# A change to a kernel

A Trainium2 kernel in raw Bass. Each change is traced through the code before it is run; then its result is given, and at the end why.

## The inputs

From the reference program:

~~~python
D_MODEL = 1024
BATCH = 1
SEQ = 512
DEPTH = 2
HEAD_DIM = 64
N_HEADS = D_MODEL // HEAD_DIM
SB_HEADS = N_HEADS // 2
NSA_HEADS = N_HEADS - SB_HEADS
NSA_KV_GROUPS = 2
FOX_HEADS = N_HEADS
CMP_LEN = 32
CMP_STRIDE = 16
SEL_LEN = 64
SEL_TOP = 16
WINDOW = 512
N_BRANCH = 3
Q_BLOCK = 128
ROPE_THETA = 500000.0
ROT_DIM = HEAD_DIM // 4
D_FF = 256 * ((8 * D_MODEL // 3 + 255) // 256)
CONV_WIDTH = 3
NORM_EPS = 1e-6
N_EVEN = (DEPTH + 1) // 2
N_ODD = DEPTH // 2
SB_W = SB_HEADS * HEAD_DIM
NSA_QW = NSA_HEADS * HEAD_DIM
NSA_KVW = NSA_KV_GROUPS * HEAD_DIM
EVEN_SPLITS = (SB_W, SB_W, SB_W, NSA_QW) + (NSA_KVW,) * 6 + (NSA_HEADS * N_BRANCH,)
EVEN_IN = sum(EVEN_SPLITS)
FOX_W = FOX_HEADS * HEAD_DIM
ODD_SPLITS = (FOX_W, FOX_W, FOX_W, FOX_HEADS)
ODD_IN = sum(ODD_SPLITS)
DEPTH_2 = 1
CTX_LEN = 256
GRID_W = 64
NA_HEADS = 8
NA_WIDTH = NA_HEADS * HEAD_DIM
NA_WIN_ROWS = 8
NA_WIN_COLS = 16
GM_GROUPS = 8
GM_CHUNK = 128
GM_WIDTH = D_MODEL // 2
PEER_HEADS = 8
EPS = 1e-6
def setup_inputs(seed=0):
    out = dict(first_inputs(seed))
    for name, value in second_inputs(seed + 1).items():
        if name != "x":
            out[name + "_2"] = value
    return out
def setup_inputs(seed=0):
    import zlib
    import numpy as np
    out = dict(_drawn_inputs(seed))
    spreads = {}
    factors = {'attn_norm': 2.957,
     'ev_cmp_pos_k': 8.0,
     'ffn_conv_b': 3.838,
     'final_norm': 2.691,
     'ctx_2': 6.579,
     'c_ctx_2': 4.355,
     'ada_b_2': 3.747,
     'norm1_g_2': 8.0,
     'norm2_g_2': 192.842,
     'na_rpb_2': 200.0,
     'gm_ln_g_2': 64.0,
     'gm_bs_2': 34.594,
     'w_proj_a_2': 2.861,
     'final_g_2': 178.181}
    for name, (base, spread) in spreads.items():
        noise = np.random.default_rng([zlib.crc32(name.encode()), seed]).standard_normal(out[name].shape)
        drawn = base * np.exp(spread * noise) if base else spread * noise
        out[name] = jnp.asarray(drawn.astype(out[name].dtype))
    for name, factor in factors.items():
        out[name] = (out[name] * factor).astype(out[name].dtype)
    return out
~~~

## The kernel

This version passes the check below. Parts that the changes do not touch are left out, as marked.

~~~python
from contextlib import ExitStack, contextmanager
import numpy as np
import concourse.bass as bass
from concourse import mybir
F32 = mybir.dt.float32
F32R = mybir.dt.float32r
BF16 = mybir.dt.bfloat16
U32 = mybir.dt.uint32
ALU = mybir.AluOpType
ACT = mybir.ActivationFunctionType
AX = mybir.AxisListType
P = 128
D = 1024
KT = D // P
T = 512
TT = T // P
DH = 64
FF = 2816
FFT = FF // P
FFH = FFT // 2
N_CMP = 31
CMP_LEN = 32
CTX = 256
CTT = CTX // P
# ... lines 25 to 30 stand in the diff
NEG = -1e30
EPS = 1e-6
COLS = {}
_at = 0
for _name, _n in (("attn_norm", 16), ("ffn_norm", 16), ("final_norm", 8), ("norm1", 8), ("norm2", 8),
                  ("final_g", 8), ("conv_w", 2 * 3 * FFT), ("conv_b", 2 * FFT), ("b_f", 1), ("ada_b", N_ADA),
                  ("ln_g", 4), ("c", 16), ("pe_k", CMP_LEN), ("pe_v", CMP_LEN)):
    COLS[_name] = _at
    _at += _n
N_COLS = _at
TABS = {}
_at = 0
for _name, _n in (("cos", T), ("sin", T), ("cos_cmp", 32), ("sin_cmp", 32), ("perm", P), ("ident", P),
                  ("causal_neg", P), ("strict_t", P), ("tri", P), ("win_neg", DH), ("cmp_neg", TT * 32),
                  ("iota", P), ("iota16", 16)):
    TABS[_name] = _at
# ... lines 47 to 54 left out
class Program:
    def __init__(self, nc, deltas):
# ... lines 57 to 62 left out
        self.pe, self.dve, self.act, self.pool = (Counter(self, n) for n in ("pe_done", "dve_done", "act_done", "pool_done"))
    def needs(self, engine, *tickets):
        for t in tickets:
            if t is None:
                continue
            if isinstance(t, (list, tuple)):
                self.needs(engine, *t)
                continue
            assert t.loop is None or t.loop is self.loop, "a ticket of a loop that has ended"
            if t.value <= 0 and t.coef == 0:
                continue
            key = (engine.engine, t.sem, t.loop.name if t.loop else None)
            assert t.value > 0, "a wait on a register's value has to be positive from the first pass on"
            if self.waited.get(key, 0) >= t.value:
                continue
            self.waited[key] = t.value
            engine.wait_ge(t.sem, t.value + t.loop.i * t.coef if t.loop and t.coef else t.value)
# ... lines 80 to 84 left out
    def fori(self, name, n):
        start = [(c, c.n) for c in self.counters]
        deltas = self.deltas.get(name, {})
        self.waited = {}
        with self.nc.Fori(0, n) as i:
            self.loop = Loop(i, name, deltas)
            yield i
        self.found[name] = {c.name: c.n - s for c, s in start}
        self.loop = None
        self.waited = {}
        for c, s in start:
            c.n = s + n * (c.n - s)
    def delta(self, name):
        return self.loop.deltas.get(name, 0) if self.loop else 0
class Counter:
    def __init__(self, prog, name, step=1):
        self.prog, self.name, self.step, self.n = prog, name, step, 0
        self.sem = prog.stack.enter_context(prog.nc.semaphore(name))
        prog.counters.append(self)
    def did(self, ins):
        self.n += 1
        ins.then_inc(self.sem, self.step)
        return self.now()
    def now(self, back=0):
        p = self.prog
        return Ticket(self.sem, (self.n - back) * self.step, p.delta(self.name) * self.step, p.loop)
def run_together(*gens):
    live = [[g, k] for g, k in gens]
    while live:
        for entry in list(live):
            for _ in range(entry[1]):
                try:
                    next(entry[0])
                except StopIteration:
                    live.remove(entry)
                    break
def program(nc, io, deltas):
    pr = Program(nc, deltas)
    top = pr.stack
    needs, PE, DVE, AC, PO = pr.needs, pr.pe, pr.dve, pr.act, pr.pool
    te, ve, sc, gp, sy = nc.tensor, nc.vector, nc.scalar, nc.gpsimd, nc.sync
    def sb(stack, name, shape, dt=F32):
        return stack.enter_context(nc.sbuf_tensor(name, shape, dt))
    bank = [top.enter_context(nc.psum_tensor(f"bank{b}", [P, 512], F32)) for b in range(8)]
    lin = bank[0:2]
    s_bank, t_bank, o_bank, x_bank = bank[2:4], bank[4:6], bank[6], bank[7]
# ... lines 131 to 135 left out
    h_hi = sb(top, "h_hi", [P, KT, T], F32R)
    h_lo = sb(top, "h_lo", [P, KT, T], F32R)
# ... lines 138 to 143 left out
    hi_done = Counter(pr, "weights_hi")
    lo_done = Counter(pr, "weights_lo")
    used = Counter(pr, "weights_used")
    plan = [("w8", 11 + 12 + 8)]
    for _ in range(2):
        plan += [("w8", 22), ("w11", 8), ("w8", 22), ("w11", 8)]
        if _ == 0:
            plan += [("w8", 1 + 24 + 8)]
    plan += [("w8", 12 + 8 + 24 + 8 + 16 + 256)]
    n_units = sum(n for _, n in plan)
    def load_weights():
        unit, at = 0, {"w8": 0, "w11": 0}
        def fetch(src, k, unit_base, row, after):
            slot = (unit_base + k) % 2
            if after is not None:
                sy.wait_ge(lo_done.sem, after)
            n = io[src].shape[2]
            sy.dma_start(w_raw[slot][:, 0:n], io[src][row, :, :].rearrange("a p n -> p (a n)") if not isinstance(row, int)
                         else io[src][row]).then_inc(w_in[slot], 16)
        for src, n in plan:
            done = 0
            while done < n and unit < 2:
                fetch(src, 0, unit, at[src], None)
                unit, done, at[src] = unit + 1, done + 1, at[src] + 1
            pairs = (n - done) // 2
            if pairs > 1:
                with sy.Fori(0, pairs) as j:
                    for k in range(2):
                        fetch(src, k, unit, bass.ds(j * 2 + (at[src] + k), 1), j * 2 + (unit + k - 1))
                unit, done, at[src] = unit + 2 * pairs, done + 2 * pairs, at[src] + 2 * pairs
            while done < n:
                fetch(src, 0, unit, at[src], unit - 1)
                unit, done, at[src] = unit + 1, done + 1, at[src] + 1
    def split_weights(blocks=KT):
        u = lo_done.n
        if pr.loop is None and u >= n_units:
# ... lines 180 to 183 left out
        free = Ticket(used.sem, u - 1, d, pr.loop)
        needs(sc, arrived, free)
        hi = hi_done.did(sc.activation(w_hi[slot][:, 0:n], w_raw[slot][:, 0:n], ACT.Copy))
        needs(ve, arrived, free, hi)
        lo_done.did(ve.tensor_tensor(w_lo[slot][:, 0:n], w_raw[slot][:, 0:n], w_hi[slot][:, 0:n], ALU.subtract))
    lin_act = [Counter(pr, f"bank{b}_read_by_act") for b in range(2)]
    lin_dve = [Counter(pr, f"bank{b}_read_by_dve") for b in range(2)]
    def unit(b, groups, then=KT, before=()):
        u = used.n
        slot = u % 2
        split_weights(then)
        needs(te, Ticket(lo_done.sem, u + 1, pr.delta("weights_lo"), pr.loop), lin_act[b].now(), lin_dve[b].now(), *before)
        last = None
        for columns, blocks in groups:
            out = lin[b][:, columns] if isinstance(columns, slice) else columns
            for k, (w, hi, lo, *ready) in enumerate(blocks):
                needs(te, ready)
                wh, wl = w_hi[slot][:, w * P:(w + 1) * P], w_lo[slot][:, w * P:(w + 1) * P]
                te.matmul(out, wh, hi, start=(k == 0), stop=False)
                te.matmul(out, wh, lo, start=False, stop=False)
                last = te.matmul(out, wl, hi, start=False, stop=(k == len(blocks) - 1))
                if k % 2:
                    yield
        return used.did(last)
    def h_unit(b, **kw):
        return unit(b, [(slice(0, T), [(k, h_hi[:, k, :], h_lo[:, k, :], h_ready[k]) for k in range(KT)])], **kw)
    def now(gen):
        while True:
            try:
                next(gen)
            except StopIteration as e:
                return e.value
    def everything():
        return [c.now() for c in (PE, DVE, AC, PO, used, lo_done, hi_done, *lin_act, *lin_dve)]
# ... lines 218 to 223 left out
    def split(hi, lo, src, *before):
        needs(sc, *before)
        a = AC.did(sc.activation(hi, src, ACT.Copy))
        needs(ve, *before)
        needs(ve, a)
        return DVE.did(ve.tensor_tensor(lo, src, hi, ALU.subtract))
# ... lines 230 to 233 left out
    def dma_in(name, dst, src, engine=None):
        c = Counter(pr, name, 16)
        return c.did((engine or sc).dma_start(dst, src))
# ... lines 237 to 272 left out
    def column_sums(src, tiles, n, out, square, ready):
        freed = [None, None]
# ... lines 275 to 284 left out
    def norm(src, n, gain, shift, hi, lo, ready=None, have_squares=True):
# ... lines 286 to 310 left out
    ADA_STEP = 2
    ADA_STEPS = N_ADA // ADA_STEP // 2
    ADA_COLS = ADA_STEP * P
    def ada_units(st):
        silu = sb(st, "silu_c", [P, KT, 2])
        rows = sb(st, "ada_rows", [2, ADA_COLS])
# ... lines 317 to 324 left out
        def steps(i, start, stop, entry):
# ... lines 326 to 329 left out
            for k in range(start, stop):
# ... lines 331 to 348 left out
                at = i * (N_ADA // 2) + k * ADA_STEP
# ... lines 350 to 373 left out
    def to_natural(vT, v_nat, s, tiles, ready, freed, reader=None):
# ... lines 375 to 380 left out
    def softmax_rows(S, Pm, width, small, k, scale, ready, guard=False, gate=None):
# ... lines 382 to 411 left out
    def nsa_phase(st, o_hi, o_lo):
# ... lines 413 to 423 left out
        keys = [sb(st, f"k_branch{b}", [P, T]) for b in range(2)]
        vals = [sb(st, f"v_branch{b}", [P, TT, P]) for b in range(2)]
# ... lines 426 to 442 left out
        with ExitStack() as cs:
# ... lines 444 to 484 left out
            free = t_vc
            for b in range(2):
                needs(sc, free)
                free = rope(keys[b][:, :], raw[:, :], T, cos, sin, t_bank[0][:, :], project(raw[:, :]), None)
            for b in range(2):
                needs(sc, free)
                free = to_natural(raw, vals[b][:, :, :], t_bank[b][:, :], TT, project(raw[:, :]), None)
# ... lines 492 to 505 left out
        def head(hh, s, gate, entry):
            rows = slice(hh * DH, hh * DH + DH)
            S, Tb, sm = s_bank[hh], t_bank[hh], small[hh]
            last_pv = entry
            for i in range(TT):
                kw = (i + 1) * P
                ready = []
# ... lines 513 to 567 left out
    def stick_phase(st, o_hi, o_lo):
# ... lines 569 to 576 left out
        work = [[sb(st, f"sb_{nm}{hh}", [P, T]) for nm in ("t", "ls", "lk", "a")] for hh in range(2)]
        later = [sb(st, f"sb_later{hh}", [P, T]) for hh in range(2)]
        ready = [None, None]
# ... lines 580 to 582 left out
        def head(hh, s, entry):
            rows = slice(hh * DH, hh * DH + DH)
# ... lines 585 to 646 left out
    def ffn_phase(layer):
        with ExitStack() as st:
# ... lines 649 to 655 left out
            def hidden_tile(f, dst, then=KT):
# ... lines 657 to 659 left out
                before = [DVE.now(), AC.now()]
# ... lines 661 to 675 left out
            for half in range(2):
# ... lines 677 to 680 left out
                last = hidden_tile(half * FFH + FFH - 1, FFH - 1, then=FFH)
# ... lines 682 to 698 left out
    def fox_phase(st, o_hi, o_lo):
# ... lines 700 to 732 left out
        ready = [None, None]
        def project(s, entry):
            ready[s] = yield from project_pair((q, k, v, vT), s, entry)
        def head(hh, s, pick, entry):
            rows = slice(hh * DH, hh * DH + DH)
# ... lines 738 to 741 left out
            s_free, pt_free, t_free = list(entry), [None, None], list(entry)
            for i in range(TT):
# ... lines 744 to 755 left out
                s_free = [s_read]
# ... lines 757 to 790 left out
    NK = T + CTX
    NKT = NK // P
    def neighbour_phase(st, y_hi, y_lo):
# ... lines 794 to 811 left out
        bias_in = [Counter(pr, f"na_bias_in{s}", 16) for s in range(2)]
        main = (slice(0, T), [(kk, h_hi[:, kk, :], h_lo[:, kk, :], h_ready[kk]) for kk in range(KT)])
        ready, b_ready = [None, None], [None, None]
        xb_read = [None]
        def project(s, pair, entry):
            needs(sc, *entry)
            t = bias_in[s].did(sc.dma_start(bias[s][:, :, :], io["bias"][pair].rearrange("a p (d c) -> p (a d) c", c=DH)))
            for n, dst in enumerate((q[s], k[s], vT)):
                b = used.n % 2
                xb = x_bank[:, (n - 1) * CTX:n * CTX] if n else None
                more = [(xb, [(kk, hc_hi[:, kk, :], hc_lo[:, kk, :]) for kk in range(KT)])] if n else []
                a = yield from unit(b, [main] + more, before=[*entry, xb_read[0]])
                needs(sc, a)
                a = lin_act[b].did(sc.activation(dst[:, 0:T], lin[b][:, :], ACT.Copy))
                if n:
                    xb_read[0] = a = AC.did(sc.activation(dst[:, T:NK], xb, ACT.Copy))
                yield
            a1 = to_natural(vT, v[s][:, 0:TT, :], lin[b], TT, [a, lin_act[b].now()], None, lin_act[b])
            xb_read[0] = a2 = to_natural(vT[:, T:NK], v[s][:, TT:NKT, :], x_bank, CTT, a, None)
            yield
# ... lines 832 to 834 left out
            ready[s] = [a1, a2]
        def head(hh, s, entry):
            rows = slice(hh * DH, hh * DH + DH)
            S, Tb = s_bank[hh], t_bank[hh]
            last = list(entry)
            for i in range(TT):
                needs(te, ready[s], *last)
                lhs = q[s][rows, i * P:(i + 1) * P]
                te.matmul(S[:, :], lhs, k[s][rows, 0:T], start=True, stop=True)
                a = PE.did(te.matmul(Tb[:, 0:CTX], lhs, k[s][rows, T:NK], start=True, stop=True))
                yield
                needs(ve, a, b_ready[s], *last)
                e0 = 14 * hh + 6 - 2 * i
                c = DVE.did(ve.scalar_tensor_tensor(sc_sb[hh][:, 0:T], S[:, :], SCALE,
                                                    bias[s][:, e0:e0 + 8, :].rearrange("p d c -> p (d c)"), ALU.mult, ALU.add))
                needs(sc, a, *last)
                b = AC.did(sc.activation(sc_sb[hh][:, T:NK], Tb[:, 0:CTX], ACT.Copy, scale=SCALE))
                yield
                pd, _ = softmax_rows(sc_sb[hh][:, :], Pm[hh][:, :], NK, small[hh], 0, 1.0, [b, c])
                yield
                needs(te, pd, c, b)
                for j in range(TT):
# ... lines 857 to 859 left out
                a = PE.did(a)
                needs(sc, a, *last)
                AC.did(sc.activation(PT[hh][:, 0:TT, :], Tb[:, :].rearrange("p (j q) -> p j q", q=P), ACT.Copy))
                b = AC.did(sc.activation(PT[hh][:, TT:NKT, :], S[:, 0:CTX].rearrange("p (j q) -> p j q", q=P), ACT.Copy))
                yield
                needs(te, b)
                for j in range(NKT):
                    a = te.matmul(o_bank[rows, i * P:(i + 1) * P], v[s][:, j, rows], PT[hh][:, j, :], start=(j == 0), stop=(j == NKT - 1))
                last = [PE.did(a)]
                yield
        def pair_out(pair):
            return split(y_hi[:, pair, :], y_lo[:, pair, :], o_bank[:, :], PE.now())
        table_set("exp_and_others")
        with pr.fori("neighbour", 2) as i:
            entry = everything()
            ready[:], b_ready[:], xb_read[:] = [None, None], [None, None], [None]
            now(project(0, bass.ds(i * 2, 1), entry))
            run_together((head(0, 0, entry), 1), (head(1, 0, entry), 1), (project(1, bass.ds(i * 2 + 1, 1), [*entry, *everything()]), 1))
            t = pair_out(bass.ds(i * 2, 1))
            run_together((head(0, 1, [t]), 1), (head(1, 1, [t]), 1))
            pair_out(bass.ds(i * 2 + 1, 1))
        barrier()
    CT = 4
    def gating_phase(st, y_hi, y_lo):
        gv = sb(st, "gv", [P, CT, T])
        u = sb(st, "gu", [P, CT, T])
        vn = sb(st, "vn", [P, TT, CT * P])
        wsT = sb(st, "wsT", [P, 8, P])
        bs = sb(st, "bs", [P, CT, P])
        t_ws = dma_in("ws_in", wsT[:, :, :], io["ws"])
        t_bs = dma_in("bs_in", bs[:, :, :], io["bs"])
        table_set("gelu_apprx_tanh_and_others")
        for name, dst in (("gv", gv), ("gu", u)):
            with pr.fori(name, CT // 2) as i:
                for j in range(2):
                    t = now(h_unit(j))
                    needs(sc, t)
                    lin_act[j].did(sc.activation(dst[:, bass.ds(i * 2 + j, 1), :], lin[j][:, :], ACT.Gelu_apprx_tanh))
        barrier()
        with ExitStack() as s2:
            mean = sb(s2, "ln_mean", [P, T])
            s = column_sums(gv, CT, T, bank[2][:, :], False, None)
            needs(ve, s)
            a = DVE.did(ve.tensor_scalar(mean[:, :], bank[2][:, :], 1.0 / (CT * P), None, ALU.mult))
# ... lines 904 to 909 left out
            for k in range(CT):
                a = DVE.did(ve.scalar_tensor_tensor(gv[:, k, :], gv[:, k, :], col("ln_g", k), ny[:, :], ALU.mult, ALU.mult))
            for n in range(TT):
                b = t_bank[n % 2]
                needs(te, a, AC.now(1) if n >= 2 else None)
                for k in range(CT):
                    c = te.transpose(b[:, k * P:(k + 1) * P], gv[:, k, n * P:(n + 1) * P], ident[:, :])
                c = PE.did(c)
                needs(sc, c)
                t_vn = AC.did(sc.activation(vn[:, n, :], b[:, :], ACT.Copy))
            tmp = [sb(s2, f"mix{k}", [P, T]) for k in range(2)]
            done = [None, None]
            for k in range(CT):
                b = s_bank[k % 2]
                needs(te, t_vn, t_ws, r, done[k % 2])
                for g2 in range(2):
                    for n in range(TT):
                        c = te.matmul(b[g2 * DH:(g2 + 1) * DH, n * P:(n + 1) * P], vn[:, n, k * P + g2 * DH:k * P + (g2 + 1) * DH],
                                      wsT[:, 2 * k + g2, :], start=True, stop=True)
                c = PE.did(c)
                needs(ve, c, t_bs, done[k % 2])
                c = DVE.did(ve.tensor_tensor(tmp[k % 2][:, :].rearrange("p (n q) -> p n q", n=TT), b[:, :].rearrange("p (n q) -> p n q", n=TT),
                                             bs[:, k, :].unsqueeze(1).to_broadcast([P, TT, P]), ALU.add))
                needs(ve, c)
                c = DVE.did(ve.tensor_tensor(tmp[k % 2][:, :], tmp[k % 2][:, :], u[:, k, :], ALU.mult))
                done[k % 2] = split(y_hi[:, k, :], y_lo[:, k, :], tmp[k % 2][:, :], c)
            barrier()
    def merge_phase(st, a_hi, a_lo, b_hi, b_lo, m_hi, m_lo):
# ... lines 938 to 941 left out
        with pr.fori("merge", KT // 2) as i:
            free = [DVE.now(), AC.now()]
            for j in range(2):
                for dst in (ga, gb):
                    b = used.n % 2
                    t = now(h_unit(b))
                    needs(sc, t, *free)
                    s = lin_act[b].did(sc.activation(dst[:, :], lin[b][:, :], ACT.Sigmoid))
                b = used.n % 2
                t = now(unit(b, [(slice(0, T), [(k, a_hi[:, k, :], a_lo[:, k, :]) for k in range(CT)]),
                                 (x_bank[:, :], [(CT + k, b_hi[:, k, :], b_lo[:, k, :]) for k in range(CT)])], before=free))
                needs(ve, t, s, lin_act[0].now(), lin_act[1].now())
                c = lin_dve[b].did(ve.tensor_tensor(ga[:, :], lin[b][:, :], ga[:, :], ALU.mult))
                d = DVE.did(ve.tensor_tensor(gb[:, :], x_bank[:, :], gb[:, :], ALU.mult))
                needs(ve, c, d, *free)
                d = DVE.did(ve.tensor_tensor(m[:, :], ga[:, :], gb[:, :], ALU.add))
                dst = bass.ds(i * 2 + j, 1)
                free = [split(m_hi[:, dst, :], m_lo[:, dst, :], m[:, :], d)]
        barrier()
    mod_flat = mod[:, :, :].rearrange("p a c -> p (a c)")
    H8 = 8
# ... lines 963 to 1025 stand in the diff
        best = sb(st, "best", [P, H8, K16])
        pos = sb(st, "pos", [P, H8, K16], U32)
        part = sb(st, "part", [P, H8, K16], U32)
        partf = sb(st, "partf", [P, H8, K16])
        idxf = sb(st, "idxf", [P, H8, 2, K16])
# ... lines 1031 to 1047 stand in the diff
            needs(sc, c)
            b = AC.did(sc.activation(res[:, 0, :], res[:, 0, :], ACT.Exp))
            needs(ve, b)
            c = DVE.did(ve.tensor_reduce(rs[:, :], g3, AX.X, ALU.add))
            needs(ve, c)
# ... lines 1053 to 1058 stand in the diff
                else:
                    c = DVE.did(ve.tensor_scalar(part[:, :, :], pos[:, :, :], 15, None, ALU.bitwise_and))
                needs(ve, c)
                c = DVE.did(ve.tensor_copy(partf[:, :, :], part[:, :, :]))
                needs(ve, c)
                o3 = oh[:, :, :, :].rearrange("p h k a -> p (h k) a")
# ... lines 1065 to 1075 stand in the diff
            a = PE.did(a)
# ... lines 1077 to 1103 stand in the diff
                            b = PO.did(gp.tensor_scalar(B[grp][:, n, :], iota[:, :], j_now[:, k + n:k + n + 1], None, ALU.is_equal))
# ... lines 1105 to 1115 stand in the diff
                        c = te.matmul(banks[grp][:, n * P:(n + 1) * P], B[grp][:, n, :], A[grp][:, n, :], start=True, stop=True)
                    pe_t[grp] = PE.did(c)
# ... lines 1118 to 1125 stand in the diff
        af = [sb(st, f"af{j}", [P, T]) for j in range(2)]
        e_hi = sb(st, "e_hi", [P, KT, T], F32R)
# ... lines 1128 to 1167 stand in the diff
    for b in range(2):
        lin_dve[b].did(ve.memset(scaled_g[:, b, :], 0.0))
    split_weights()
    norm(x, T, gain_of("attn_norm"), None, h_hi, h_lo, t_x, False)
    even_phase()
    norm(x, T, gain_of("ffn_norm"), None, h_hi, h_lo)
    ffn_phase(0)
    norm(x, T, gain_of("attn_norm", KT), None, h_hi, h_lo)
    odd_phase()
    norm(x, T, gain_of("ffn_norm", KT), None, h_hi, h_lo)
    ffn_phase(1)
    norm_plain(gain_of("final_norm"), True)
    norm(x, T, lambda k: scaled_g[:, 0, k:k + 1], lambda k: mod[:, k, 0:1], h_hi, h_lo)
    with ExitStack() as st:
        ya = [sb(st, f"ya{p}", [P, CT, T], F32R) for p in range(2)]
        yb = [sb(st, f"yb{p}", [P, CT, T], F32R) for p in range(2)]
        with ExitStack() as s2:
            neighbour_phase(s2, *ya)
        with ExitStack() as s2:
            gating_phase(s2, *yb)
        with ExitStack() as s2:
            m_hi, m_lo = (sb(s2, f"m_part{p}", [P, KT, T], F32R) for p in range(2))
            merge_phase(s2, *ya, *yb, m_hi, m_lo)
            out_proj("out2", m_hi, m_lo, lambda n: mod_flat[:, bass.ds(n * 2 + 4 * KT, 1)])
            barrier()
    norm(x, T, lambda k: scaled_g[:, 2, k:k + 1], lambda k: mod[:, 3 * KT + k, 0:1], h_hi, h_lo)
    peer_phase()
    norm_plain(gain_of("final_g"), False)
    y_out = Counter(pr, "y_out", 16)
    needs(sc, everything())
    t = y_out.did(sc.dma_start(io["out"], x[:, :, :]))
    needs(sc, t)
    assert used.n == n_units == lo_done.n, (used.n, n_units, lo_done.n)
    pr.stack.close()
    return pr.found
def units_of(w, blocks=KT):
    k, n = w.shape
    return w.reshape(blocks, P, n // P, P).transpose(2, 1, 0, 3).reshape(n // P, P, blocks * P)
# ... lines 1206 to 1209 left out
def by_tile(v):
    return v.reshape(-1, P).T
def tables():
# ... lines 1213 to 1216 left out
    for c, s, pos in (("cos", "sin", np.arange(T)), ("cos_cmp", "sin_cmp", np.arange(N_CMP) * 16 + CMP_LEN - 1)):
        ang = (pos.astype(np.float32)[None, :] * inv[:, None]).astype(np.float32).astype(np.float64)
        cos, sin = np.ones((P, len(pos))), np.zeros((P, len(pos)))
        for base in (0, DH):
            for half in (0, 8):
                cos[base + half:base + half + 8] = np.cos(ang)
                sin[base + half:base + half + 8] = np.sin(ang)
# ... lines 1224 to 1239 left out
    put("win_neg", np.concatenate([win, win]))
    tok = np.arange(T).reshape(TT, P)
    end = np.arange(32) * 16 + CMP_LEN - 1
    cm = np.where(end[None, None, :] <= tok[:, :, None], 0.0, NEG).astype(np.float32)
    put("cmp_neg", cm.transpose(1, 0, 2).reshape(P, TT * 32))
# ... lines 1245 to 1247 left out
def layout(a):
# ... lines 1249 to 1255 left out
    small += [np.concatenate([head(nq, p), head(nq, p + 4)], 1) for p in range(4)]
    small += [pair(w, p) for p in range(4) for w in (sq, sk, sv)]
    u8 = [units_of(w) for w in small]
    wo = a["ev_w_out"][0]
    rows = [wo[0:512]] + [wo[512 + h * DH:512 + (h + 1) * DH] for p in range(4) for h in (p, p + 4)]
    u8.append(units_of(np.concatenate(rows)))
    u11 = []
    for layer in range(2):
        if layer == 1:
            od = a["od_w_in"][0]
            f = od[:, 3072:3088]
            u8.append(units_of(np.concatenate([padded(f, DH), padded(f, DH)], 1)))
            u8 += [units_of(pair(od[:, 1024 * n:1024 * (n + 1)], p)) for p in range(8) for n in range(3)]
            u8.append(units_of(a["od_w_out"][0]))
        w = units_of(a["ffn_w_in"][layer]).reshape(2, FFT, P, D)
        u8.append(w.transpose(1, 0, 2, 3).reshape(2 * FFT, P, D))
        w = a["ffn_w_out"][layer]
        u11 += [units_of(w[h * FFH * P:(h + 1) * FFH * P], FFH) for h in range(2)]
    w = a["w_in_2"][0]
    u8 += [units_of(pair(w[:, 512 * n:512 * (n + 1)], p)) for p in range(4) for n in range(3)]
    u8 += [units_of(w[:, 2048:2560]), units_of(w[:, 1536:2048])]
    pab = np.concatenate([a["w_proj_a_2"][0], a["w_proj_b_2"][0]])
    three = np.stack([units_of(w[:, 2560:3584]), units_of(w[:, 3584:4608]), units_of(pab)], 1)
    u8.append(three.reshape(24, P, D))
    u8.append(units_of(a["w_out_2"][0]))
# ... lines 1281 to 1287 stand in the diff
    out["x"] = to_tiles(a["x"][0])
    out["ctx"] = to_tiles(a["ctx_2"][0])
    cols = np.zeros((P, N_COLS), np.float32)
    def put(name, m):
        cols[:, COLS[name]:COLS[name] + m.shape[1]] = m
    for name, key in (("attn_norm", "attn_norm"), ("ffn_norm", "ffn_norm"), ("final_norm", "final_norm"), ("norm1", "norm1_g_2"),
                      ("norm2", "norm2_g_2"), ("final_g", "final_g_2"), ("conv_w", "ffn_conv_w"), ("conv_b", "ffn_conv_b"),
                      ("ada_b", "ada_b_2"), ("ln_g", "gm_ln_g_2")):
        put(name, by_tile(np.ascontiguousarray(a[key]).reshape(-1)))
    bf = np.zeros((P, 1), np.float32)
    bf[0:16, 0] = bf[DH:DH + 16, 0] = a["od_b_f"][0]
    put("b_f", bf)
    put("c", np.stack([by_tile(a["c_2"].reshape(-1)), by_tile(a["c_ctx_2"])], 2).reshape(P, 16))
    for name, key in (("pe_k", "ev_cmp_pos_k"), ("pe_v", "ev_cmp_pos_v")):
        put(name, np.concatenate([a[key][0].T, a[key][0].T]))
    out["cols"] = cols
    cw = np.zeros((2, P, CMP_LEN, P), np.float32)
    for n, key in enumerate(("ev_cmp_w_k", "ev_cmp_w_v")):
        w = a[key][0].reshape(CMP_LEN, DH, DH).transpose(1, 0, 2)
# ... lines 1307 to 1314 left out
    out["bias"] = b.transpose(0, 1, 3, 2, 4).reshape(4, 2, P, 14, DH).transpose(0, 2, 1, 3, 4).reshape(4, P, 28 * DH)
    out["ws"] = a["gm_ws_2"][0].transpose(2, 0, 1)
    out["bs"] = np.repeat(a["gm_bs_2"][0].reshape(4, 2, 1, P), DH, axis=2).reshape(4, P, P).transpose(1, 0, 2)
    out["keys"] = a["peer_keys_2"][0].reshape(16, P, P).transpose(2, 0, 1)
    return {k: np.ascontiguousarray(v) for k, v in out.items()}
def build(nc, shapes, deltas):
    io = {n: nc.dram_tensor(f"in_{n}", v, F32, kind="ExternalInput").ap() for n, v in shapes.items()}
    io["out"] = nc.dram_tensor("out_y", (P, KT, T), F32, kind="ExternalOutput").ap()
    return program(nc, io, deltas)
def kernel(**inputs):
    from concourse import bacc
    from concourse.bass_utils import run_bass_kernel_spmd
# ... lines 1327 to 1329 left out
    for _ in range(2):
# ... lines 1331 to 1334 left out
    return np.ascontiguousarray(y.transpose(2, 1, 0).reshape(1, T, D))
~~~

## The check

Each version is built for the chip and then run in the instruction-level simulator with its race detector on. The run must end, and the outputs must be finite and agree with the reference within bounds. A version can fail by a data race, a semaphore race, a deadlock, NaN or inf, wrong values, a read of memory that it has not written, or a refusal by the build. The simulator fills memory that was never written with NaN and refuses most reads of bytes that still belong to an earlier tile. The race detector takes semaphore waits and drains, with what follows from them, as order. Queue order serves between TensorE's matmuls and transposes, except in the row-tile case below; on another engine it does not order a compute instruction's write after an earlier compute instruction's read, whatever the distance. It also counts as data races, when nothing orders them, two engines on one PSUM bank and 32-partition quadrant, reads included; two matmuls from different row tiles of one tiling mode into one bank and quadrant; and two Pool instructions in which different Q7 cores both read or both write the same 16 partitions, the cores being counted from each operand's start partition. A wait on an engine's compute instruction covers its earlier compute instructions. Most reads of SBUF or PSUM bytes last written under another tensor's name are refused, padding included.

## Change 1, to the kernel above

~~~diff
--- before.py
+++ after.py
@@ -25,6 +25,7 @@
 N_ADA = 6 * KT
 HK = 128
 PEER_GROUPS = 16
+AHEAD = 5
 TOK_BATCH = 32
 N_BATCH = T // TOK_BATCH
 SCALE = 0.125
@@ -963,63 +964,95 @@
     K16 = 16
     G_TOK = 16
     G_BATCH = T // G_TOK
+    AHEAD_COMBINE = 24 // TT
+    u_dram = nc.dram_tensor("hidden_ahead", (AHEAD * H8, P, T), F32).ap()
     g_dram = nc.dram_tensor("expert_weights", (G_BATCH, P, HK, G_TOK), F32).ap()
-    def top16(vals, index, src, work, ready):
+    def top16(rows, ready):
         first = pr.needs_first
         first(ve, ready)
-        a = DVE.did(ve.max(vals[0], src))
-        first(ve, a)
-        DVE.did(ve.max_index(index[0], vals[0], src))
-        a = DVE.did(ve.match_replace(work, vals[0], src, -3e38))
-        first(ve, a)
-        a = DVE.did(ve.max(vals[1], work))
-        first(ve, a)
-        return DVE.did(ve.max_index(index[1], vals[1], work))
+        got = [DVE.did(ve.max(vals[0], src)) for vals, index, src, work in rows]
+        for n, (vals, index, src, work) in enumerate(rows):
+            first(ve, got[n])
+            DVE.did(ve.max_index(index[0], vals[0], src))
+            got[n] = DVE.did(ve.match_replace(work, vals[0], src, -3e38))
+        for n, (vals, index, src, work) in enumerate(rows):
+            first(ve, got[n])
+            got[n] = DVE.did(ve.max(vals[1], work))
+        for n, (vals, index, src, work) in enumerate(rows):
+            first(ve, got[n])
+            last = DVE.did(ve.max_index(index[1], vals[1], work))
+        return last
+    def ahead_units(at, n, stage, spill):
+        for k in range(n):
+            b = used.n % 2
+            t = yield from h_unit(b)
+            needs(sc, t, spill[b].now())
+            a = lin_act[b].did(sc.activation(stage[b][:, :], lin[b][:, :], ACT.Copy))
+            needs(sc, a)
+            spill[b].did(sc.dma_start(u_dram[bass.ds(at + k, 1), :, :].rearrange("a p t -> (a p) t"), stage[b][:, :]))
+            yield
     def peer_phase():
         with ExitStack() as st:
+            stage = [sb(st, f"u_stage{b}", [P, T]) for b in range(2)]
+            spill = [Counter(pr, f"u_out{b}", 16) for b in range(2)]
             gT = sb(st, "gT", [P, T])
             iT = sb(st, "iT", [P, T])
             jT = sb(st, "jT", [P, T])
             with ExitStack() as s2:
-                retrieve(s2, gT, iT, jT)
+                retrieve(s2, gT, iT, jT, stage, spill)
                 barrier()
             with ExitStack() as s2:
-                scatter(s2, gT, iT, jT)
+                scatter(s2, gT, iT, jT, stage, spill)
                 barrier()
+            state["u_written"] = [c.now() for c in spill]
         with ExitStack() as st:
             experts(st)
             barrier()
-    def retrieve(st, gT, iT, jT):
+    def retrieve(st, gT, iT, jT, stage, spill):
         keysT = sb(st, "keysT", [P, 16, P])
-        t_keys = dma_in("keys_in", keysT[:, :, :], io["keys"])
+        t_keys = [spill[b].did(sc.dma_start(keysT[:, 8 * b:8 * b + 8, :], io["keys"][:, 8 * b:8 * b + 8, :])) for b in range(2)]
         iota16 = sb(st, "iota16", [P, K16])
         t_iota = dma_in("iota16_in", iota16[:, :], tabs("iota16", K16))
+        KEYS_STEP = 4
         qT = [sb(st, f"pq{j}", [P, T]) for j in range(2)]
         s_sb = [sb(st, f"ps{j}", [P, TT, P]) for j in range(2)]
-        work = sb(st, "pwork", [P, 256])
+        work = [sb(st, f"pwork{j}", [P, 256]) for j in range(2)]
         vals = sb(st, "pvals", [P, TT, 16, K16])
         index = sb(st, "pindex", [P, TT, 16, K16], U32)
-        two_v = sb(st, "ptwo_v", [P, TT, 2, K16])
-        two_i = sb(st, "ptwo_i", [P, TT, 2, K16], U32)
-        with pr.fori("keys", 8) as i:
-            before = [DVE.now(), PE.now(), AC.now()]
-            for j in range(2):
-                t = now(h_unit(j))
-                needs(sc, t, *before)
-                a = lin_act[j].did(sc.activation(qT[j][:, :], lin[j][:, :], ACT.Copy))
-                needs(te, a, t_keys, *before)
+        now_v = sb(st, "pnow_v", [P, TT, KEYS_STEP, K16])
+        now_i = sb(st, "pnow_i", [P, TT, KEYS_STEP, K16], U32)
+        with pr.fori("keys", 16 // KEYS_STEP) as i:
+            q_in, s_in, s_free = [None] * KEYS_STEP, [None] * KEYS_STEP, [None] * KEYS_STEP
+            def query(j):
+                b = j % 2
+                t = yield from h_unit(b)
+                needs(sc, t, PE.now())
+                q_in[j] = lin_act[b].did(sc.activation(qT[b][:, :], lin[b][:, :], ACT.Copy))
+            def match(j, before):
+                b = j % 2
+                needs(te, q_in[j], t_keys, before, s_in[j - 2] if j >= 2 else None)
                 for n in range(TT):
-                    a = te.matmul(t_bank[j][:, n * P:(n + 1) * P], qT[j][:, n * P:(n + 1) * P],
-                                  keysT[:, bass.ds(i * 2 + j, 1), :], start=True, stop=True)
+                    a = te.matmul(t_bank[b][:, n * P:(n + 1) * P], qT[b][:, n * P:(n + 1) * P],
+                                  keysT[:, bass.ds(i * KEYS_STEP + j, 1), :], start=True, stop=True)
                 a = PE.did(a)
-                needs(sc, a)
-                a = AC.did(sc.activation(s_sb[j][:, :, :], t_bank[j][:, :].rearrange("p (n k) -> p n k", n=TT), ACT.Copy))
-                for n in range(TT):
-                    a = top16([two_v[:, n, j, 0:8], two_v[:, n, j, 8:16]], [two_i[:, n, j, 0:8], two_i[:, n, j, 8:16]],
-                              s_sb[j][:, n, :], work[:, 0:P], [a, DVE.now()])
-            needs(ve, a)
-            DVE.did(ve.tensor_copy(vals[:, :, bass.ds(i * 2, 2), :], two_v[:, :, :, :]))
-            DVE.did(ve.tensor_copy(index[:, :, bass.ds(i * 2, 2), :], two_i[:, :, :, :]))
+                needs(sc, a, before if j < 2 else s_free[j - 2])
+                s_in[j] = AC.did(sc.activation(s_sb[b][:, :, :], t_bank[b][:, :].rearrange("p (n k) -> p n k", n=TT), ACT.Copy))
+                yield
+                for n0 in range(0, TT, 2):
+                    two = [([now_v[:, n, j, 0:8], now_v[:, n, j, 8:16]], [now_i[:, n, j, 0:8], now_i[:, n, j, 8:16]],
+                            s_sb[b][:, n, :], work[n % 2][:, 0:P]) for n in (n0, n0 + 1)]
+                    s_free[j] = top16(two, [s_in[j], DVE.now()])
+                    yield
+            start = [AC.now(), DVE.now()]
+            for j in range(KEYS_STEP):
+                if j:
+                    run_together((query(j), 1), (match(j - 1, start), 1))
+                else:
+                    now(query(j))
+            now(match(KEYS_STEP - 1, start))
+            needs(ve, DVE.now())
+            DVE.did(ve.tensor_copy(vals[:, :, bass.ds(i * KEYS_STEP, KEYS_STEP), :], now_v[:, :, :, :]))
+            DVE.did(ve.tensor_copy(index[:, :, bass.ds(i * KEYS_STEP, KEYS_STEP), :], now_i[:, :, :, :]))
         barrier()
         cand = sb(st, "cand", [P, H8, K16, K16])
         oh = sb(st, "oh", [P, H8, K16, K16])
@@ -1031,17 +1064,19 @@
         rs = sb(st, "prs", [P, H8])
         res = sb(st, "pres", [P, 3, P])
         table_set("exp_and_others")
-        with pr.fori("combine", TT) as i:
-            needs(ve, everything(), t_iota)
+        def combine(i):
+            needs(ve, AC.now(), PE.now(), DVE.now(), t_iota)
             mine = bass.ds(i, 1)
             v4 = vals[:, mine, :, :].rearrange("p a (h c) k -> p (a h) c k", c=2)
             first = v4[:, :, 0, :].unsqueeze(3).to_broadcast([P, H8, K16, K16])
             second = v4[:, :, 1, :].unsqueeze(2).to_broadcast([P, H8, K16, K16])
             a = DVE.did(ve.tensor_tensor(cand[:, :, :, :], first, second, ALU.add))
             DVE.did(ve.tensor_copy(idxf[:, :, :, :].rearrange("p h c k -> p (h c) k"), index[:, mine, :, :].rearrange("p a c k -> p (a c) k")))
-            for h in range(H8):
-                src = cand[:, h, :, :].rearrange("p a b -> p (a b)")
-                a = top16([best[:, h, 0:8], best[:, h, 8:16]], [pos[:, h, 0:8], pos[:, h, 8:16]], src, work[:, :], [a, DVE.now()])
+            for h0 in range(0, H8, 2):
+                two = [([best[:, h, 0:8], best[:, h, 8:16]], [pos[:, h, 0:8], pos[:, h, 8:16]],
+                        cand[:, h, :, :].rearrange("p a b -> p (a b)"), work[h % 2][:, :]) for h in (h0, h0 + 1)]
+                a = top16(two, [a, DVE.now()])
+                yield
             needs(ve, a)
             g3 = res[:, 0, :].rearrange("p (h k) -> p h k", h=H8)
             c = DVE.did(ve.tensor_tensor(g3, best[:, :, :], best[:, :, 0:1].to_broadcast([P, H8, K16]), ALU.subtract))
@@ -1053,6 +1088,7 @@
             c = DVE.did(ve.reciprocal(rs[:, :], rs[:, :]))
             needs(ve, c)
             c = DVE.did(ve.tensor_tensor(g3, g3, rs[:, :].unsqueeze(2).to_broadcast([P, H8, K16]), ALU.mult))
+            yield
             for half in range(2):
                 if half == 0:
                     c = DVE.did(ve.tensor_scalar(part[:, :, :], pos[:, :, :], 4, None, ALU.logical_shift_right))
@@ -1065,11 +1101,14 @@
                 c = DVE.did(ve.tensor_tensor(o3, partf[:, :, :].rearrange("p h k -> p (h k)").unsqueeze(2).to_broadcast([P, HK, K16]),
                                              iota16[:, :].unsqueeze(1).to_broadcast([P, HK, K16]), ALU.is_equal))
                 needs(ve, c)
+                yield
                 c = DVE.did(ve.tensor_tensor(oh[:, :, :, :], oh[:, :, :, :],
                                              idxf[:, :, half, :].unsqueeze(2).to_broadcast([P, H8, K16, K16]), ALU.mult))
                 needs(ve, c)
+                yield
                 c = DVE.did(ve.tensor_reduce(res[:, 1 + half, :], o3, AX.X, ALU.add))
                 needs(ve, c)
+                yield
             needs(te, c)
             for n in range(3):
                 a = te.transpose(t_bank[0][:, n * P:(n + 1) * P], res[:, n, :], ident[:, :])
@@ -1077,27 +1116,30 @@
             needs(sc, a)
             for n, dst in enumerate((gT, iT, jT)):
                 AC.did(sc.activation(dst[:, bass.ds(i * P, P)], t_bank[0][:, n * P:(n + 1) * P], ACT.Copy))
-    def scatter(st, gT, iT, jT):
+        with pr.fori("combine", TT) as i:
+            run_together((combine(i), 1), (ahead_units(i * AHEAD_COMBINE, AHEAD_COMBINE, stage, spill), 3))
+    def scatter(st, gT, iT, jT, stage, spill):
         iota = sb(st, "iota", [P, P])
         A = [sb(st, f"oneA{b}", [P, 4, P]) for b in range(4)]
         B = [sb(st, f"oneB{b}", [P, 4, P]) for b in range(4)]
-        j_now = sb(st, "j_now", [P, 2 * G_TOK])
+        j_now = sb(st, "j_now", [P, 4 * G_TOK])
         G = [sb(st, f"G{b}", [P, HK, G_TOK]) for b in range(2)]
         banks = s_bank + t_bank
         out = [Counter(pr, f"G_dma{b}", 16) for b in range(2)]
         t_iota = [out[b].did(sc.dma_start(iota[:, b * DH:(b + 1) * DH], tabs("iota", P)[:, b * DH:(b + 1) * DH])) for b in range(2)]
         needs(ve, t_iota)
         needs(gp, t_iota)
-        with pr.fori("scatter", G_BATCH // 2) as i:
+        def batches(i):
             pe_t = [PE.now(3 - b) for b in range(4)]
             act_t = [AC.now(3 - b) for b in range(4)]
             pr.needs_first(gp, PO.now())
-            b = PO.did(gp.tensor_copy(j_now[:, :], jT[:, bass.ds(i * 2 * G_TOK, 2 * G_TOK)]))
+            b = PO.did(gp.tensor_copy(j_now[:, :], jT[:, bass.ds(i * 4 * G_TOK, 4 * G_TOK)]))
             pr.needs_first(gp, b)
-            for half in range(2):
+            for quarter in range(4):
+                half = quarter % 2
                 needs(sc, out[half].now())
                 for grp in range(4):
-                    k = half * G_TOK + grp * 4
+                    k = quarter * G_TOK + grp * 4
                     if grp % 2:
                         pr.needs_first(gp, pe_t[grp])
                         for n in range(4):
@@ -1105,11 +1147,11 @@
                         needs(ve, pe_t[grp])
                     else:
                         needs(ve, pe_t[grp])
-                        four = jT[:, bass.ds(i * 2 * G_TOK + k, 4)]
+                        four = jT[:, bass.ds(i * 4 * G_TOK + k, 4)]
                         b = DVE.did(ve.tensor_tensor(B[grp][:, :, :], iota[:, :].unsqueeze(1).to_broadcast([P, 4, P]),
                                                      four.unsqueeze(2).to_broadcast([P, 4, P]), ALU.is_equal))
                     for n in range(4):
-                        tok = bass.ds(i * 2 * G_TOK + (half * G_TOK + grp * 4 + n), 1)
+                        tok = bass.ds(i * 4 * G_TOK + (k + n), 1)
                         a = DVE.did(ve.tensor_scalar(A[grp][:, n, :], iota[:, :], iT[:, tok], gT[:, tok], ALU.is_equal, ALU.mult))
                     needs(te, a, b, act_t[grp])
                     for n in range(4):
@@ -1118,8 +1160,13 @@
                     needs(sc, pe_t[grp])
                     act_t[grp] = AC.did(sc.activation(G[half][:, :, grp * 4:grp * 4 + 4],
                                                       banks[grp][:, :].rearrange("p (t i) -> p i t", t=4), ACT.Copy))
+                    yield
                 needs(sc, act_t[3])
-                out[half].did(sc.dma_start(g_dram[bass.ds(i * 2 + half, 1), :, :, :].rearrange("a p i t -> (a p) i t"), G[half][:, :, :]))
+                out[half].did(sc.dma_start(g_dram[bass.ds(i * 4 + quarter, 1), :, :, :].rearrange("a p i t -> (a p) i t"), G[half][:, :, :]))
+        passes = G_BATCH // 4
+        units = AHEAD * H8 // passes - TT * AHEAD_COMBINE // passes
+        with pr.fori("scatter", passes) as i:
+            run_together((batches(i), 1), (ahead_units(i * units + TT * AHEAD_COMBINE, units, stage, spill), 1))
         state["g_written"] = [c.now() for c in out]
     def experts(st):
         Gin = sb(st, "Gin", [P, G_BATCH, H8, G_TOK])
@@ -1128,40 +1175,83 @@
         e_lo = sb(st, "e_lo", [P, KT, T], F32R)
         g_in = Counter(pr, "G_in", 16)
         needs(gp, state["g_written"])
+        half_in = [Counter(pr, f"ahead_in{s}", 16) for s in range(2)]
+        halves = [sb(st, f"ahead{s}", [P, KT // 2, T]) for s in range(2)]
+        af_free = [None, None]
+        e_parts = ((e_hi, e_lo), (h_hi, h_lo))
         def fetch_g(i, free):
             needs(gp, free)
-            return g_in.did(gp.dma_start(Gin[:, :, :, :].rearrange("p b i t -> p b (i t)"),
-                                         g_dram[:, :, bass.ds(i * H8, H8) if not isinstance(i, int) else slice(i * H8, (i + 1) * H8), :]
-                                         .rearrange("b p i t -> p b (i t)")))
-        def group(i, last):
-            t_g = g_in.now()
-            freed = [DVE.now(), DVE.now()]
-            parts = []
-            for j in range(KT):
-                b = j % 2
-                t = now(h_unit(b))
-                needs(sc, t, freed[b])
-                a = lin_act[b].did(sc.activation(af[b][:, :], lin[b][:, :], ACT.Gelu_apprx_tanh))
-                needs(ve, a, t_g)
-                c = DVE.did(ve.tensor_tensor(af[b][:, :].rearrange("p (b t) -> p b t", t=G_TOK),
-                                             af[b][:, :].rearrange("p (b t) -> p b t", t=G_TOK), Gin[:, :, j, :], ALU.mult))
-                freed[b] = split(e_hi[:, j, :], e_lo[:, j, :], af[b][:, :], c)
-                parts.append(freed[b])
-            if not last:
-                fetch_g(i + 1, c)
+            g_in.did(gp.dma_start(Gin[:, :, :, :].rearrange("p b i t -> p b (i t)"),
+                                  g_dram[:, :, bass.ds(i * H8, H8) if not isinstance(i, int) else slice(i * H8, (i + 1) * H8), :]
+                                  .rearrange("b p i t -> p b (i t)")))
+        def fetch_ahead(i, half, free):
+            needs(gp, free)
+            at = i * KT + half * (KT // 2)
+            src = u_dram[at:at + KT // 2, :, :] if isinstance(i, int) else u_dram[bass.ds(at, KT // 2), :, :]
+            half_in[half].did(gp.dma_start(halves[half][:, :, :], src.rearrange("u p t -> p u t")))
+        def hidden(j, src, ready, reader, parts, t_g):
+            b = j % 2
+            needs(sc, ready, af_free[b])
+            a = reader.did(sc.activation(af[b][:, :], src, ACT.Gelu_apprx_tanh))
+            needs(ve, a, t_g)
+            c = DVE.did(ve.tensor_tensor(af[b][:, :].rearrange("p (b t) -> p b t", t=G_TOK),
+                                         af[b][:, :].rearrange("p (b t) -> p b t", t=G_TOK), Gin[:, :, j, :], ALU.mult))
+            af_free[b] = split(parts[0][:, j, :], parts[1][:, j, :], af[b][:, :], c)
+            return af_free[b], c, a
+        def v_units(parts, ready, squares=False, meanwhile=None):
             for n in range(KT):
                 b = n % 2
-                t = now(unit(b, [(slice(0, T), [(k, e_hi[:, k, :], e_lo[:, k, :], parts[k]) for k in range(KT)])]))
+                t = now(unit(b, [(slice(0, T), [(k, parts[0][:, k, :], parts[1][:, k, :], ready[k]) for k in range(KT)])]))
+                if meanwhile:
+                    meanwhile(n)
                 needs(ve, t)
                 a = lin_dve[b].did(ve.scalar_tensor_tensor(x[:, n, :], lin[b][:, :], mod[:, 5 * KT + n, 0:1], x[:, n, :], ALU.mult, ALU.add))
-                if last:
+                if squares:
                     add_squares(n, x[:, n, :], a)
-        fetch_g(0, everything())
+        def whole_group():
+            t_g = g_in.now()
+            af_free[:] = [DVE.now(), DVE.now()]
+            ready = []
+            for j in range(KT):
+                t = now(h_unit(j % 2))
+                r, c, _ = hidden(j, lin[j % 2][:, :], t, lin_act[j % 2], e_parts[0], t_g)
+                ready.append(r)
+            return ready, c
+        def fill(parts, busy, then):
+            t_g, t_h = g_in.now(), [c.now() for c in half_in]
+            ready = []
+            def tile(j):
+                half, at = divmod(j, KT // 2)
+                needs(sc, busy)
+                r, c, a = hidden(j, halves[half][:, at, :], t_h[half], AC, parts, t_g)
+                ready.append(r)
+                if then is not None and at == KT // 2 - 1:
+                    fetch_ahead(then, half, a)
+                    if half:
+                        fetch_g(then, c)
+            return tile, ready
+        needs(gp, state["u_written"])
+        fetch_g(AHEAD, everything())
+        for half in range(2):
+            fetch_ahead(0, half, None)
         table_set("gelu_apprx_tanh_and_others")
-        with pr.fori("experts", PEER_GROUPS - 1) as i:
-            group(i, False)
+        with pr.fori("experts", PEER_GROUPS - AHEAD - 1) as i:
+            ready, c = whole_group()
+            fetch_g(i + (AHEAD + 1), c)
+            v_units(e_parts[0], ready)
+        ready, c = whole_group()
+        fetch_g(0, c)
+        tile, filled = fill(e_parts[1], used.now(), 1)
+        v_units(e_parts[0], ready, meanwhile=tile)
+        with pr.fori("experts_ahead", (AHEAD - 1) // 2) as i:
+            for s in range(2):
+                ready = filled if s else [DVE.now()] * KT
+                if not s:
+                    af_free[:] = [DVE.now(), DVE.now()]
+                tile, filled = fill(e_parts[s], used.now(), i + 3 if s else i * 2 + 2)
+                v_units(e_parts[1 - s], ready, meanwhile=tile)
         clear_squares()
-        group(PEER_GROUPS - 1, True)
+        v_units(e_parts[1], [DVE.now()] * KT, squares=True)
     state = {}
     def gain_of(name, off=0):
         return lambda k: col(name, off + k)
@@ -1281,7 +1371,7 @@
     u8.append(units_of(a["peer_wq_2"][0]))
     U = a["peer_u_2"][0].reshape(PEER_GROUPS, 8, P, KT, P).transpose(0, 1, 4, 3, 2).reshape(PEER_GROUPS, 8, P, D)
     V = a["peer_v_2"][0].reshape(PEER_GROUPS, 8, P, KT, P).transpose(0, 3, 2, 1, 4).reshape(PEER_GROUPS, 8, P, D)
-    u8.append(np.concatenate([U, V], 1).reshape(PEER_GROUPS * 16, P, D))
+    u8 += [m.reshape(-1, P, D) for m in (U[:AHEAD], np.concatenate([U[AHEAD:], V[AHEAD:]], 1), V[:AHEAD])]
     ada = a["ada_w_2"][0].reshape(KT, P, -1, 256).transpose(2, 1, 0, 3)
     out = {"ada_w": ada, "w8": np.concatenate(u8), "w11": np.concatenate(u11), "tabs": tables()}
     to_tiles = lambda m: m.T.reshape(KT, P, -1).transpose(1, 0, 2)
~~~

### Trace

1. The hunks in order.
   - Constants: `AHEAD = 5`, `AHEAD_COMBINE = 24 // TT` = 6, `u_dram` (40, P, 512).
   - `top16` takes rows and runs them in four stages.
   - `ahead_units`: lin banks, `stage`, `spill` semaphores, ACT-queue DMA.
   - `peer_phase` passes `stage`/`spill` and records `u_written`.
   - `retrieve`: keys come in two DMAs counted on `spill`; 4 passes of 4 keys; query and match interleaved on `qT`, `s_sb`, `t_bank`, `work[2]`.
   - `combine` is a generator, its start wait is narrower, and 6 units run beside it per pass.
   - `scatter`: four batches a pass, `j_now` of 64 columns, 2 units beside.
   - `experts`: `halves`, `half_in`, `h_hi/h_lo` as second hidden buffer, a new loop.
   - `layout`: weight order U[:5], (U,V)[5:], V[:5].

2. Do unit counts and weight order agree? Queries: 4×4 = 16, the `peer_wq` rows. Combine: 4×6 = 24. Scatter: `passes` = 32//4 = 8, `units` = 5−3 = 2, so 16. Sum 40 = U[:5]. The experts loop has 16−5−1 = 10 passes of 16 units (groups 5..14), then group 15: 176 units. The `v_units` for ahead groups number 4 in the loop and 1 after: 40. Total 256, as in `plan`. Start row `i * units + 24` ends at 14+24+1 = 39, inside 40.

3. `top16`, two rows. Stage one writes `vals[0]` for rows 0 and 1. Stage two waits `got[n]` before reading it, and writes `work[n]`. Stage three waits the `match_replace` ticket, stage four the second `max` ticket. Can row 0 of the next call overwrite `work[0]` while it is read? Every call passes `DVE.now()` in `ready`, which includes the last `max_index`. The Trainium skill's VectorE page says a same-engine read-after-write is not safe without a semaphore; each such pair here has one.

4. Keys loop, first pass. `query(0)` fills `qT[0]`. Then `query(1)` runs beside `match(0)`: match reads `qT[0]`, query writes `qT[1]`. At `query(2)`, `qT[0]` is rewritten after `needs(sc, t, PE.now())`, which covers `match(0)`. `t_bank[0]` is rewritten by `match(2)` after `s_in[0]`, and `s_sb[0]` after `s_free[0]`. Tiles 0 and 1 of a later pass wait `before` = `[AC.now(), DVE.now()]` taken at pass start, which covers the previous pass's matches 2 and 3. The copies into `vals` columns i*4..i*4+3 follow `needs(ve, DVE.now())`. On the last pass that is columns 12..15. Keys are indexed the same way.

5. `spill` counts. Each keys DMA brings its `spill` to 16, so the first `spill[b].now()` in combine is positive and the assertion in `needs` holds. Per unit: ACT waits the earlier spill, copies the bank to `stage[b]`, waits `a`, then starts the DMA. Thus one DMA is in flight per semaphore, and an intermediate count cannot stand for another. Six units (or two) per pass keep `b` in step with the register coefficients.

6. `combine` lost `everything()`. What did the removed waits hold? `res` is read by PE transposes and `t_bank[0]` by ACT; `AC.now(), PE.now(), DVE.now()` keep both at the DVE. PE's next transpose waits `c`, a DVE ticket after that wait, so bank `t_bank[0]` is free. The dropped counters belong to lin banks and weights, guarded inside `unit`. The Exp set stays loaded; the added ACT work is Copy, which the Trainium skill lists as filler in every set. The interleaved `yield`s come after tickets are emitted and leave `oh`, `part` and `idxf` with their waits.

7. Scatter. `PE.now(3 - b)` and `AC.now(3 - b)` name the last four groups. Do the added units shift those counts? No: they increment `used`, `lo_done`, `hi_done`, `lin_act` and `spill` only. `j_now` is rewritten after `PO.now()`; k reaches 3*16+12+3 = 63, inside 64 columns. `G[half]` is rewritten at quarter 2 after `out[half].now()`. Row `i*4+quarter` ends at 31. Banks 2–5 are disjoint from lin banks 0–1.

8. Experts, fetch indices. First `fetch_g(5)`, in the loop 6..15, then 0 after group 15's last multiply. The first `fill` takes group 0 and fetches 1. Loop i=0: s=0 fills group 1, fetches 2; s=1 fills 2, fetches `i + 3` = 3. i=1: s=0 fills 3, fetches 4; s=1 fills 4 and fetches 4 again. `i + 3` looks like the wrong stride, yet i*2+3 = 5 would leave `u_dram`; 3 then 4 is correct and in bounds, the last fetch being redundant. `v_units` runs 0,1,2,3 in the loop, then 4 from `e_parts[1]`.

9. Buffers there. The first `fill` overwrites `h_hi/h_lo`; `busy` = `used.now()` follows all h units of group 15. Each later fill waits the `used` count after the previous `v_units`, the reader of that pair. The low part is written by DVE after the ACT ticket. `ready` at s=1 is the list filled at s=0, bound before `filled` is replaced. At s=0 `DVE.now()` covers the last split, hence the ACT part too.

10. `halves[half]` is refetched after `a`, the AC ticket of its fourth reader, which covers earlier ones; `t_h` and `t_g` are captured before the refetch. Gin waits `c` of tile 7. `u_written` and `g_written` are waited on gp before the first fetch. Old `G` bytes under `e_hi`/`e_lo` are written only after `c`, which waited `t_g`, itself behind `g_written`. `af` lies over old `A`/`B`, closed by the barrier.

11. Do the redundant fetches of group 4 in the last pass have a waiter? None: the last `v_units` waits for neither `g_in` nor `half_in`, and `everything()` holds neither `g_in` nor `half_in`. Their target bytes are released before `norm_plain`. A race needs a new tensor placed there. The lines of `norm_plain`, `norm` and `barrier` are left out. Gating uses `ny` while none of its printed lines allocates it, which hints at permanent norm scratch. This remains open, without a printed conflict.

12. Space. Experts hold Gin 16, af 4, e 32 and halves 16 = 68 KiB. The merge stage holds `ya`, `yb`, `m` at 64 KiB plus its scratch, and neighbour holds more. Apart from SP's waits on `lo_done` in `load_weights`, which the change does not touch, every wait names an already emitted increment, and no cycle of waits appears.

13. Weighing: orders, indices, counts and weights agree. The riskiest new access is the overwriting of `h_hi/h_lo`, closed by `needs(sc, busy)`. The leftover fetch in step 11 is the one possible data race, and it depends on lines not printed. The forecast is a pass.

Verdict before the run: it passes the check (chance of passing: 75 in 100).

### Result

The version failed with a semaphore race.

~~~text
SemaphoreRace: The program ends on core 0 but no engine of the core is ordered after these semaphore increments. Wait for each on core 0 before the program ends (a plain Pool drain also waits for Pool's own DMAs):
  semaphore $139 G_in: Pool (I-19873) (incremented it to 272)
  semaphore $140 ahead_in0: Pool (I-19614) (incremented it to 96)
  semaphore $141 ahead_in1: Pool (I-19865) (incremented it to 96)
~~~

## Trying a fix

Step 11 found the missing waiter. After the redundant fetches, `g_in` stands at 17*16 = 272 and each `half_in` at 6*16 = 96, the message's values. One engine must wait for all three; a DVE wait before the last `v_units` also reaches the barrier through `lin_dve`.

~~~diff
--- before.py
+++ after.py
@@ -1252,4 +1252,5 @@
                 v_units(e_parts[1 - s], ready, meanwhile=tile)
         clear_squares()
+        needs(ve, g_in.now(), [c.now() for c in half_in])
         v_units(e_parts[1], [DVE.now()] * KT, squares=True)
     state = {}
~~~

The DVE waits for 272, 96 and 96 before its last accumulations, whose increments `everything()` carries to the end. Every fetch depends only on earlier ACT and DVE tickets, so the wait closes no cycle. It adds no bytes and no weight unit, and the target bytes are settled before later tensors. The remaining risk is wrong values or another fault that the end-of-program message hid; the traced group and buffer order speaks against it. Chance of passing: 88 in 100.

The patched version passed the check.

The run confirms that the three final increments were the fault and that one DVE wait orders them; it was not run on a chip. The patch cures it, giving up the overlap of the redundant fetches with the last accumulations. That the wait "reaches the barrier" rests on left-out lines. "Every fetch depends only on earlier ACT and DVE tickets" is false: `fetch_g(AHEAD, everything())` also waits for `PE`. "One engine must wait for all three" is too strict: each increment needs some engine ordered after it, and the engines may differ. Fetching nothing in the last fill should also mend it, but was not run. That fill stands in a runtime loop whose first pass needs the same fetches, so one way would be to take the last pass out of the loop.

## Why change 1 failed

The deciding rule is the message's: some engine must be ordered after each DMA's increment before the program ends. Before the change, `if not last:` withheld the surplus fetch and VectorE waited for every fetch. Harm on a chip is unclear: the Trainium skill's DMA page says only the full count means that the data landed, so nothing guaranteed it before the program's end.

The trace in hindsight. Step 11 reached the place and stopped short: it asked only whether a later tensor takes the bytes, as if an unawaited completion mattered only through a data conflict. The check's class of semaphore race was never tried on it. The printed end of `program`, `needs(sc, everything())` followed by a wait for `y_out` alone, does not pick up the last fetches. The message shows that no left-out line does so either.

Step 8 had called the last fetch merely redundant, and step 12 tested waits against increments but never final increments against waits. Step 13 then carried the matter as a possible data race and forecast a pass.

Step 6 says that the dropped counters belong to lin banks and weights, but `PO` was dropped too. The printed lines of `retrieve` give Pool no compute instruction, so this did no harm. Step 12's remark that the neighbour phase "holds more" has no printed sum behind it.

To carry over. When a change adds semaphore increments by DMAs, such as those of a prefetch inside a loop, count each such semaphore to its final value and find what orders some engine after it before the program ends: a wait or, for Pool's own DMAs, a plain Pool drain. A last fetch that nobody consumes still needs this, and a catch-all list of counters does not reach a fetch that it does not name and that no engine raising its counters has waited for.
